# A change to a kernel

A Trainium2 kernel in raw Bass. Each change is traced through the code before it is run; then its result is given, and at the end why.

## The inputs

From the reference program:

~~~python
D_MODEL = 1024
BATCH = 1
SEQ = 256
DEPTH = 1
DEC_BATCH = 8
DEC_SEQ = 8
PAST_LEN = 2048
PAGE_SIZE = 128
D_MIX = D_MODEL
CONV_W = D_MIX // 2
CONV_GROUPS = 8
CONV_K = 3
LRU_W = D_MIX - CONV_W
LRU_HEADS = 8
LRU_HEAD_DIM = LRU_W // LRU_HEADS
LRU_CONV_K = 4
LRU_C = 8.0
N_EXPERTS = 32
TOP_K = 4
D_FF = D_MODEL
SWIGLU_LIMIT = 7.0
SWIGLU_ALPHA = 1.702
MOE_BLOCK = 128
LN_EPS = 1e-5
RMS_EPS = 1e-6
DEEPNORM_ALPHA = (2.0 * DEPTH) ** 0.25
DEEPNORM_BETA = (8.0 * DEPTH) ** -0.25
IN_COLS = 3 * CONV_W + 2 * LRU_W
kernel_name = "hybrid_conv_rglru_moe_decoder_step"
~~~

The reference program's inputs, by name, type and shape:

~~~text
x_prompt: float32 [1, 256, 1024]
x_sample: float32 [8, 8, 1024]
state_conv_a: float32 [1, 8, 2, 512]
state_conv_b: float32 [1, 8, 3, 512]
state_lru_h: float32 [1, 8, 512]
w_in: float32 [1, 1024, 2560]
conv_a_w: float32 [1, 3, 512]
conv_b_w: float32 [1, 4, 512]
conv_b_b: float32 [1, 512]
lru_wa: float32 [1, 8, 64, 64]
lru_ba: float32 [1, 512]
lru_wi: float32 [1, 8, 64, 64]
lru_bi: float32 [1, 512]
lru_lambda: float32 [1, 512]
gn_a: float32 [1, 512]
gn_b: float32 [1, 512]
w_out: float32 [1, 1024, 1024]
ln1_g: float32 [1, 1024]
ln1_b: float32 [1, 1024]
router_w: float32 [1, 1024, 32]
router_b: float32 [1, 32]
exp_w_gate: float32 [1, 32, 1024, 1024]
exp_b_gate: float32 [1, 32, 1024]
exp_w_up: float32 [1, 32, 1024, 1024]
exp_b_up: float32 [1, 32, 1024]
exp_w_down: float32 [1, 32, 1024, 1024]
exp_b_down: float32 [1, 32, 1024]
ln2_g: float32 [1, 1024]
ln2_b: float32 [1, 1024]
~~~

## The kernel

This version passes the check below. Parts that the changes do not touch are left out, as marked.

~~~python
import math
from contextlib import ExitStack
import concourse.bass as bass
from concourse import mybir
P = 128
D = 1024
CH = D // P
SEQ = 256
NB, DS = 8, 8
T = SEQ + NB * DS
TILES = [(0, 128), (128, 128), (256, 64)]
CW = 512
# ... lines 13 to 18 left out
NE, TOPK = 32, 4
UT = 64
MAXU = NE + T * TOPK // UT
TABW = MAXU + 1
# ... lines 23 to 29 stand in the diff
LRU_C = 8.0
GELU_A, GELU_B = 0.044715, math.sqrt(2.0 / math.pi)
ROW_WA, ROW_WB, ROW_CB, ROW_BA, ROW_BI, ROW_LAM, ROW_GA, ROW_GB = 0, 3, 7, 8, 9, 10, 11, 12
ROW_SA, ROW_SB, ROW_H0, ROWS = 13, 29, 53, 61
OUT_PA, OUT_PB, OUT_PH, OUT_SA, OUT_SB, OUT_SH, OUTS = 0, 2, 5, 6, 22, 46, 54
IN_GROUPS = [(3, 3), (4, 4), (2, 5), (0, 3), (1, 4)]
# ... lines 36 to 44 stand in the diff
        def sb(name, shape, dt=fp32):
            return ctx.enter_context(nc.sbuf_tensor(name, shape, dt))
        def sem(name):
            return ctx.enter_context(nc.semaphore(name))
        ring = sb("ring", [P, NSLOT, SLOTW])
        x = sb("x", [P, 3, D])
        xT = sb("xT", [P, CH, T])
        ident = sb("ident", [P, P])
        ones = sb("ones", [P, P])
# ... lines 54 to 66 stand in the diff
        ln_b = sb("ln_b", [P, D])
        stats = sb("stats", [P, 3, 12])
# ... lines 69 to 80 stand in the diff
        def carve(parts, *dims, dt=fp32):
            n = math.prod(dims)
            v = area[0:parts, at[0]:at[0] + n]
            at[0] += n
            assert at[0] <= AREA, at[0]
            if dt != fp32:
                v = v.bitcast(dt)
            if len(dims) == 2:
                v = v.rearrange("p (a b) -> p a b", b=dims[1])
            elif len(dims) == 3:
                v = v.rearrange("p (a b c) -> p a b c", b=dims[1], c=dims[2])
            return v
# ... lines 93 to 97 left out
        mult = carve(P, CT, OW)
# ... lines 99 to 110 left out
        rms = carve(P, 6)
        states = carve(P, CT, 64)
        states_out = carve(OUTS, CW)
# ... lines 114 to 120 stand in the diff
        top_f = carve(P, 3, TOPK)
        gates = carve(P, 3, TOPK)
        gsum = carve(P, 6)
        onehot = carve(P, 3, TOPK * NE)
        chosen_f = carve(P, 3, NE)
        more = carve(P, NE, T // UT - 1)
# ... lines 127 to 140 stand in the diff
        xTu = carve(P, HALF)
        hTu = carve(P, HALF)
        g_min = carve(P, HALF)
        up_clip = carve(P, HALF)
        sig = carve(P, HALF)
# ... lines 146 to 180 stand in the diff
        w_in_v = a["w_in"][0].rearrange("(c p) n -> p c n", p=P)
        w_out_v = a["w_out"][0].rearrange("(c p) n -> p c n", p=P)
        experts = [a["exp_w_gate"][0], a["exp_w_up"][0], a["exp_w_down"][0]]
        biases = [a["exp_b_gate"][0], a["exp_b_up"][0], a["exp_b_down"][0]]
        def slot_src(s, e):
            m = experts[s // 2]
            rows = m[e, (s % 2) * HALF:(s % 2 + 1) * HALF, :] if isinstance(e, int) else \
                m[bass.ds(e, 1), (s % 2) * HALF:(s % 2 + 1) * HALF, :].rearrange("o k n -> (o k) n")
            return rows.rearrange("(c p) n -> p c n", p=P)
        def slot(s):
            return ring[:, s, :].rearrange("p (c n) -> p c n", n=D)
        def sample_cols(v_, j):
            w_ = v_[:, j, S0:OW]
            return bass.AP(tensor=w_.tensor, offset=w_.offset, ap=[w_.ap[0], (SEG, NB), (1, DS)])
        @block.sync
# ... lines 196 to 202 stand in the diff
                    first_col += 2 * P
                    sp.dma_start(ring[:, s, :].rearrange("p (c n) -> p c n", n=CW)[:, :, 0:2 * P],
                                 w_in_v[:, :, g * CW:first_col]).then_inc(S["first_cols"], 16)
                if i == 1:
                    sp.wait_ge(S["params_in"], 16 * 11)
                sp.dma_start(ring[:, s, :].rearrange("p (c n) -> p c n", n=CW)[:, :, first_col - g * CW:CW],
                             w_in_v[:, :, first_col:(g + 1) * CW]).then_inc(slot_loaded[s], 16)
            for s in range(3):
                sp.dma_start(slot(s), slot_src(s, 0)).then_inc(slot_loaded[s], 16)
            for i, (g, s) in enumerate(IN_GROUPS[3:]):
                sp.wait_ge(S["proj_done"], CT * (i + 1))
                sp.dma_start(ring[:, s, :].rearrange("p (c n) -> p c n", n=CW),
                             w_in_v[:, :, g * CW:(g + 1) * CW]).then_inc(slot_loaded[s], 16)
            sp.wait_ge(S["proj_done"], 3 * CT)
            sp.dma_start(slot(5), w_out_v[:, CT:CH, :]).then_inc(slot_loaded[5], 16)
            sp.wait_ge(S["proj_done"], 4 * CT)
            sp.dma_start(slot(3), w_out_v[:, 0:CT, :]).then_inc(slot_loaded[3], 16)
# ... lines 220 to 228 stand in the diff
            sp.wait_ge(S["tab_ok"], 1)
            with sp.Fori(1, NE) as e:
                used = sp.value_load(units_through[0:1, bass.ds(e - 1, 1)], min_val=1, max_val=MAXU)
# ... lines 232 to 246 stand in the diff
        def _(pool):
            g = nc.gpsimd
            step = [0]
            def settle(ins):
                step[0] += 1
                ins.then_inc(S["pool_step"], 1)
                pool.wait_ge(S["pool_step"], step[0])
            settle(g.memset(ident[:, :], 0.0))
            g.affine_select(out=ident[:, :], in_=ident[:, :], compare_op=ALU.not_equal, fill=1.0, base=0,
                            pattern=[[-1, P]], channel_multiplier=1).then_inc(S["ident_ok"], 1)
            g.memset(ones[:, :], 1.0).then_inc(S["consts_ok"], 1)
            settle(g.memset(ones_bf[:, :], 1.0))
# ... lines 259 to 267 stand in the diff
                            base=UT - 1, pattern=[[-1, P]], channel_multiplier=UT).then_inc(S["consts_ok"], 1)
            settle(g.iota(iota_i[:, :], pattern=[[1, P]], base=0, channel_multiplier=0))
# ... lines 270 to 278 stand in the diff
                last = g.tensor_copy(
                    xl_pad[:, j, samples].rearrange("p (b s) -> p b s", s=SEG)[:, :, 0:3],
# ... lines 281 to 303 left out
            last.then_inc(S["states_ok"], 1)
            pool.wait_ge(S["ln1_in"], 32)
# ... lines 306 to 322 stand in the diff
                pool.dma_start(bias_rows[:, m, :], src).then_inc(S[s], 16)
            pool.wait_ge(S["states_dma"], 96)
# ... lines 325 to 368 stand in the diff
            step = [0]
            def settle(ins):
                step[0] += 1
                ins.then_inc(S["act_step"], 1)
                act.wait_ge(S["act_step"], step[0])
            for row, name, n in ((ROW_WA, "conv_a_w", 3), (ROW_WB, "conv_b_w", 4)):
                act.dma_start(params[row:row + n, :], a[name][0]).then_inc(S["params_in"], 16)
            for row, name in ((ROW_CB, "conv_b_b"), (ROW_BA, "lru_ba"), (ROW_BI, "lru_bi"), (ROW_LAM, "lru_lambda"),
                              (ROW_GA, "gn_a"), (ROW_GB, "gn_b")):
                act.dma_start(params[row:row + 1, :], a[name]).then_inc(S["params_in"], 16)
            act.dma_start(params[ROW_SA:ROW_SB, :], a["state_conv_a"][0].rearrange("b k c -> (b k) c"))\
                .then_inc(S["params_in"], 16)
            act.dma_start(params[ROW_SB:ROW_H0, :], a["state_conv_b"][0].rearrange("b k c -> (b k) c"))\
                .then_inc(S["params_in"], 16)
            act.dma_start(params[ROW_H0:ROWS, :], a["state_lru_h"][0]).then_inc(S["params_in"], 16)
            act.wait_ge(S["bd_zero"], 1)
            for dst, name in ((wa_bd, "lru_wa"), (wi_bd, "lru_wi")):
                for odd in range(2):
                    act.dma_start(dst[64 * odd:64 * odd + 64, :, 64 * odd:64 * odd + 64],
                                  a[name][0].rearrange("(j two) i o -> two i j o", two=2)[odd])\
                        .then_inc(S["gatew_in"], 16)
            act.dma_start(router_w[:, :, :], a["router_w"][0].rearrange("(c p) e -> p c e", p=P))\
                .then_inc(S["router_in"], 16)
            act.dma_start(router_b[:, :], a["router_b"].partition_broadcast(P).rearrange("p o n -> p (o n)"))\
                .then_inc(S["router_in"], 16)
            for v, name in ((ln_g, "ln1_g"), (ln_b, "ln1_b")):
                act.dma_start(v[:, :], a[name].partition_broadcast(P).rearrange("p o n -> p (o n)"))\
                    .then_inc(S["ln1_in"], 16)
            act.wait_ge(S["lam_abs"], 1)
            s_.activation(small[:, 1, :], small[:, 0, :], ACT.Exp, scale=-1.0).then_inc(S["lam_exp"], 1)
            act.wait_ge(S["lam_w"], 1)
            s_.activation(small[:, 3, :], small[:, 2, :], ACT.Ln).then_inc(S["lam_ln"], 1)
            for j in range(CT):
                act.wait_ge(S["proj_done"], j + 1)
                s_.copy(xl_pad[:, j, HIST:S0], bank[j][:, 0:SEQ])
                s_.copy(xl_pad[:, j, S0:FW].rearrange("p (b s) -> p b s", s=SEG)[:, :, HIST:SEG],
                        bank[j][:, SEQ:T].rearrange("p (b s) -> p b s", s=DS)).then_inc(S["xl_ok"], 1)
            for j in range(CT):
                act.wait_ge(S["proj_done"], CT + j + 1)
                s_.copy(gl[:, j, :], bank[j][:, 0:T]).then_inc(S["gl_ok"], 1)
# ... lines 409 to 413 left out
            for j in range(CT):
                act.wait_ge(S["proj_done"], 2 * CT + j + 1)
                s_.copy(gate_c[:, j, :], bank[j][:, 0:T]).then_inc(S["c_ok"], 1)
                gate_sigmoids(j)
            act.wait_ge(S["gelu_in"], 1)
            s_.activation(tmp[:, :, 0:T], tmp[:, :, 0:T], ACT.Tanh, scale=GELU_B).then_inc(S["gelu_t"], 1)
# ... lines 420 to 426 left out
            s_.activation(mult, mult, ACT.Sqrt).then_inc(S["mult_ok"], 1)
# ... lines 428 to 441 left out
            s_.activation(rms[0:UT, 2:3], rms[0:UT, 2:3], ACT.Sqrt).then_inc(S["rmsb_ok"], 1)
            act.wait_ge(S["plain_ok"], CT)
            s_.activation(tmp[:, :, 0:T], plain_a[:, :, 0:T], ACT.Square).then_inc(S["sqa_ok"], 1)
            act.wait_ge(S["rmsa_in"], 1)
            s_.activation(rms[:, 3:5], rms[:, 3:5], ACT.Sqrt)
            s_.activation(rms[0:UT, 5:6], rms[0:UT, 5:6], ACT.Sqrt).then_inc(S["rmsa_ok"], 1)
            act.wait_ge(S["states_psum"], 1)
            s_.copy(states_out, bank[6][0:OUTS, :]).then_inc(S["states_sb"], 1)
            act.wait_ge(S["states_sb"], 1)
            for name, col, n in (("prompt_conv_a", OUT_PA, 2), ("prompt_conv_b", OUT_PB, 3), ("prompt_lru_h", OUT_PH, 1),
                                 ("sample_conv_a", OUT_SA, 16), ("sample_conv_b", OUT_SB, 24),
                                 ("sample_lru_h", OUT_SH, 8)):
                dst = a[name][0]
                if "conv" in name:
                    dst = dst.rearrange("b k c -> (b k) c")
                act.dma_start(dst, states_out[col:col + n, :]).then_inc(S["states_dma"], 16)
            def x1t(t):
                act.wait_ge(S["x1t_psum"], t + 1)
# ... lines 460 to 465 left out
                last.then_inc(S["x1t_act"], 1)
            for t, (t0, n) in enumerate(TILES):
                act.wait_ge(S["var_ok"], t + 1)
                s_.activation(rstd[0:n, t:t + 1], rstd[0:n, t:t + 1], ACT.Sqrt).then_inc(S["rstd_ok"], 1)
                if t == 0:
                    act.wait_ge(S["shift_ok"], 1)
                    s_.activation(x[:, 0, :], x[:, 0, :], ACT.Identity, bias=shift[:, 0:1],
                                  scale=rstd[:, 0:1]).then_inc(S["norm_ok"], 1)
# ... lines 474 to 476 left out
            x1t(2)
            for t, (t0, n) in enumerate(TILES):
# ... lines 479 to 488 stand in the diff
            n_unit = act.value_load(units_through[0:1, NE - 1:NE], min_val=NE, max_val=MAXU)
# ... lines 490 to 509 stand in the diff
            v = nc.vector
            step = [0]
            def settle(ins):
                step[0] += 1
                ins.then_inc(S["dve_step"], 1)
                dve.wait_ge(S["dve_step"], step[0])
# ... lines 516 to 538 left out
            v.tensor_scalar(w, q, 1.0, None, ALU.add).then_inc(S["lam_w"], 1)
# ... lines 540 to 583 left out
            v.scalar_tensor_tensor(mult, tmp, 1.0, mult, ALU.add, ALU.mult).then_inc(S["one_m"], 1)
# ... lines 585 to 595 left out
            v.tensor_tensor_scan(h, decay.rearrange("p c w -> p (c w)"), drive.rearrange("p c w -> p (c w)"),
                                 0.0, ALU.mult, ALU.add).then_inc(S["h_ok"], 1)
# ... lines 598 to 632 left out
            def inv_rms_in(col, s):
# ... lines 634 to 637 left out
                v.reciprocal(rms[0:UT, col + 2:col + 3], rms[0:UT, col + 2:col + 3]).then_inc(S[s], 1)
# ... lines 639 to 644 left out
            def add_product(t, banks, col, s):
                n = TILES[t][1]
                for h_ in range(2):
                    src = banks[h_][0:n, :] if t < 2 else banks[h_][UT * h_:UT * h_ + UT, :]
# ... lines 649 to 653 left out
            for t in range(3):
                dve.wait_ge(S["lru_psum"], t + 1)
# ... lines 656 to 660 left out
            def moments(src, t, n, s):
                v.bn_stats(stats[0:n, t, 0:6], src[0:n, t, 0:512])
                settle(v.bn_stats(stats[0:n, t, 6:12], src[0:n, t, 512:1024]))
                settle(v.bn_aggr(mean_var[0:n, t, :], stats[0:n, t, :].rearrange("p (a b) -> p a b", b=6)))
                settle(v.tensor_scalar(rstd[0:n, t:t + 1], mean_var[0:n, t, 1:2], LN_EPS, None, ALU.add))
                v.reciprocal(rstd[0:n, t:t + 1], rstd[0:n, t:t + 1]).then_inc(S[s], 1)
            def offset():
                v.scalar_tensor_tensor(shift[:, 0:1], mean_var[:, 0, 0:1], -1.0, rstd[:, 0:1],
                                       ALU.mult, ALU.mult).then_inc(S["shift_ok"], 1)
            def affine(dst, t, n, centred, root, s):
                v.scalar_tensor_tensor(dst[0:n, t, :], dst[0:n, t, :], mean_var[0:n, t, 0:1], ln_g[0:n, :],
                                       ALU.subtract, ALU.mult).then_inc(S[centred], 1)
                dve.wait_ge(S[centred], t)
                dve.wait_ge(S[root], t + 1)
                v.scalar_tensor_tensor(dst[0:n, t, :], dst[0:n, t, :], rstd[0:n, t:t + 1], ln_b[0:n, :],
                                       ALU.mult, ALU.add).then_inc(s, 1)
            dve.wait_ge(S["ln1_in"], 32)
            def residual(t):
                n = TILES[t][1]
                dve.wait_ge(S["out_psum"], t + 1)
                dve.wait_ge(S["lru_left"], t + 1)
                add_product(t, [bank[i] for i in CONV_BANKS[t]], 3, "resid_ok")
                dve.wait_ge(S["resid_ok"], t + 1)
                moments(x, t, n, "var_ok")
            def best_experts(t):
                n = TILES[t][1]
                dve.wait_ge(S["logit_psum"], t + 1)
                settle(v.tensor_tensor(logits[0:n, t, :], bank[LOGIT_BANKS[t]][0:n, 0:NE], router_b[0:n, :], ALU.add))
                settle(v.max(top_v[0:n, t, :], logits[0:n, t, :]))
                v.tensor_scalar(gsum[0:n, t:t + 1], top_v[0:n, t, 0:1], -1.0, None, ALU.mult).then_inc(S["top_ok"], 1)
                settle(v.max_index(top_i[0:n, t, :].bitcast(u32), top_v[0:n, t, :], logits[0:n, t, :]))
                settle(v.tensor_copy(top_f[0:n, t, :], top_i[0:n, t, 0:TOPK].bitcast(u32)))
                hot = onehot[0:n, t, :].rearrange("p (k e) -> p k e", e=NE)
                settle(v.tensor_tensor(hot, iota_e[0:n, :].unsqueeze(1).to_broadcast([n, TOPK, NE]),
                                       top_f[0:n, t, :].unsqueeze(2).to_broadcast([n, TOPK, NE]), ALU.is_equal))
                settle(v.reduce_sum(chosen_f[0:n, t, :], hot.rearrange("p k e -> p e k"), AX.X))
                v.tensor_copy(chosen[0:n, t, :], chosen_f[0:n, t, :]).then_inc(S["chosen_ok"], 1)
            def normed_gates(t):
                n = TILES[t][1]
                dve.wait_ge(S["exp_ok"], t + 1)
                settle(v.reciprocal(gsum[0:n, 3 + t:4 + t], gsum[0:n, 3 + t:4 + t]))
                settle(v.tensor_scalar(gates[0:n, t, :], gates[0:n, t, :], gsum[0:n, 3 + t:4 + t], None, ALU.mult))
# ... lines 703 to 708 stand in the diff
            residual(1)
            affine(x, 1, P, "centred_ok", "rstd_ok", x1_ok[1])
            residual(2)
            affine(x, 2, UT, "centred_ok", "rstd_ok", x1_ok[2])
            dve.wait_ge(S["router_in"], 32)
            best_experts(0)
            best_experts(1)
            normed_gates(0)
            best_experts(2)
            dve.wait_ge(S["rank_psum"], 1)
            counts = bank[6][:, 3 * NE:4 * NE]
            settle(v.tensor_tensor(more, counts.unsqueeze(2).to_broadcast([P, NE, T // UT - 1]),
# ... lines 721 to 797 stand in the diff
                                               ident[0:n, 0:n])
                last.then_inc(S["xt_psum"], 1)
            pe.wait_ge(S["xt_dve"], 3)
            def by_channel():
                pe.wait_ge(S["params_in"], 16 * 11)
# ... lines 803 to 822 left out
            for gi, (g, s) in enumerate(IN_GROUPS):
                seen[s] += 1
                w = ring[:, s, :].rearrange("p (c n) -> p c n", n=CW)
                for j in range(CT):
                    if gi == 0 and j == 0:
                        pe.wait_ge(S["first_cols"], 16)
# ... lines 829 to 839 left out
                    if gi == 2:
                        if j == 0:
# ... lines 842 to 848 stand in the diff
                sides = [(h_, c) for h_ in range(2) for c in range(CT)] if t < 2 else \
                    [(h_, c) for c in range(CT) for h_ in range(2)]
                for h_, c in sides:
                    out = bank[banks[h_]][0:n, :] if t < 2 else bank[banks[h_]][UT * h_:UT * h_ + UT, :]
                    last = mm(out, mixT[:, grp * CT + c, t0:t0 + n], slot(s)[:, c, h_ * 512:(h_ + 1) * 512],
# ... lines 854 to 858 left out
            for t in range(3):
# ... lines 860 to 864 left out
                out_product(t, LRU_BANKS[t], 1, 5).then_inc(S["lru_psum"], 1)
            pe.wait_ge(slot_loaded[3], 48)
            for t in range(3):
                if t:
                    pe.wait_ge(S["lru_left"], (None, 1, 3)[t])
                out_product(t, CONV_BANKS[t], 0, 3).then_inc(S["out_psum"], 1)
                if t == 0:
                    pe.wait_ge(S["states_ok"], 1)
                    pe.wait_ge(S["lru_left"], 2)
# ... lines 874 to 877 left out
            pe.wait_ge(S["router_in"], 32)
            def x1t(t):
                t0, n = TILES[t]
                pe.wait_ge(x1_ok[t], 1)
# ... lines 882 to 885 left out
                last.then_inc(S["x1t_psum"], 1)
            def router(t):
                t0, n = TILES[t]
                pe.wait_ge(S["x1t_act"], t + 1)
# ... lines 890 to 892 left out
                last.then_inc(S["logit_psum"], 1)
# ... lines 894 to 900 left out
            pe.wait_ge(S["chosen_ok"], 3)
            for t, (t0, n) in enumerate(TILES):
                for t2 in range(t):
                    mm(bank[6][:, t * NE:(t + 1) * NE], ones_bf[:, :], chosen[:, t2, :],
                       start=t2 == 0, stop=False)
                mm(bank[6][:, t * NE:(t + 1) * NE], earlier_bf[0:n, :], chosen[0:n, t, :],
                   start=t == 0, stop=True)
            for t, (t0, n) in enumerate(TILES):
# ... lines 909 to 935 stand in the diff
            with pe.Fori(0, n_unit) as u:
                e = pe.value_load(unit_expert[0:1, bass.ds(u, 1)], min_val=0, max_val=NE - 1)
                def product(b, m, left, s):
                    for hf in range(2):
                        pe.wait_ge(slot_loaded[2 * m + hf], e * 16 + 16 * (PRIOR[2 * m + hf] + 1))
                        w = slot(2 * m + hf)
                        for c in range(4):
                            lhsT = left[:, c * P + hf * UT:c * P + hf * UT + UT]
                            end = hf == 1 and c == 3
                            for side in range(2):
                                last = mm(bank[b][side * UT:(side + 1) * UT, :], lhsT,
                                          w[:, c, side * HALF:(side + 1) * HALF], start=False, stop=end,
                                          skip_group_check=True)
# ... lines 949 to 951 left out
                def biased(b, m):
                    return mm(bank[b][:, :], half_sel[:, :], bias_rows[:, m, :], start=True, stop=False,
                              skip_group_check=True)
                pe.wait_ge(S["xu_ok"], u + 1)
                pe.wait_ge(S["gu_bias_in"], u * 32 + 32)
# ... lines 957 to 974 stand in the diff
        "ln2_g", "ln2_b"]
_OUTS = [("y_prompt", (1, SEQ, D)), ("y_sample", (NB, DS, D)), ("prompt_conv_a", (1, 1, 2, CW)),
# ... lines 977 to 993 left out
~~~

## The check

Each version is built for the chip and then run in the instruction-level simulator with its race detector on. The run must end, and the outputs must be finite and agree with the reference within bounds. A version can fail by a data race, a semaphore race, a deadlock, NaN or inf, wrong values, a read of memory that it has not written, or a refusal by the build. The simulator fills memory that was never written with NaN and refuses most reads of bytes that still belong to an earlier tile.

## Change 1, to the kernel above

~~~diff
--- before.py
+++ after.py
@@ -23,7 +23,6 @@
 HALF = D // 2
 SLOTW = 4 * D
 NSLOT = 6
-EMPTY = 65536.0
 ALPHA = 2.0 ** 0.25
 LIMIT, SWISH = 7.0, 1.702
 LN_EPS, RMS_EPS = 1e-5, 1e-6
@@ -36,9 +35,10 @@
 LRU_BANKS = [(4, 5), (6, 1), (0, 0)]
 CONV_BANKS = [(2, 3), (4, 5), (0, 0)]
 LOGIT_BANKS = [1, 7, 3]
+SUM_BANKS = [(5, 6), (7, 4), (1, 1)]
 PRIOR = [0, 0, 0, 3, 2, 2]
 def hybrid_layer(nc, a):
-    fp32, bf16, fp16 = mybir.dt.float32, mybir.dt.bfloat16, mybir.dt.float16
+    fp32, bf16 = mybir.dt.float32, mybir.dt.bfloat16
     i32, u32 = mybir.dt.int32, mybir.dt.uint32
     ALU, ACT, AX = mybir.AluOpType, mybir.ActivationFunctionType, mybir.AxisListType
     with ExitStack() as ctx:
@@ -54,13 +54,12 @@
         ones_bf = sb("ones_bf", [P, P], bf16)
         earlier_bf = sb("earlier_bf", [P, P], bf16)
         half_sel = sb("half_sel", [2, P])
-        half_off = sb("half_off", [P, 1])
         iota_i = sb("iota_i", [P, P], i32)
         iota_e = sb("iota_e", [P, NE])
-        iota_u = sb("iota_u", [P, TABW])
+        unit_base = sb("unit_base", [P, TABW])
         unit_steps = sb("unit_steps", [P, T // UT - 1])
         iota_s = sb("iota_s", [P, UT])
-        tok_val = sb("tok_val", [P, 3])
+        part_1 = sb("part_1", [P, 1])
         router_w = sb("router_w", [P, CH, NE])
         router_b = sb("router_b", [P, NE])
         ln_g = sb("ln_g", [P, D])
@@ -69,12 +68,8 @@
         mean_var = sb("mean_var", [P, 3, 2])
         rstd = sb("rstd", [P, 3])
         shift = sb("shift", [P, 3])
-        unit_rows = sb("unit_rows", [P, TABW], i32)
-        unit_gate = sb("unit_gate", [P, TABW])
         unit_expert = sb("unit_expert", [1, TABW], i32)
         units_through = sb("units_through", [1, NE], i32)
-        rows_g = sb("rows_g", [P, 1], i32)
-        rows_s = sb("rows_s", [P, 1], i32)
         AREA = 15600
         area = sb("area", [P, AREA])
         at = [0]
@@ -114,7 +109,7 @@
         mixer_end = at[0]
         mixT = sb("mixT", [P, CH, T])
         at[0] = 0
-        scaled = carve(P, 3, D)
+        total = carve(P, 3, D)
         logits = carve(P, 3, NE)
         top_v = carve(P, 3, 8)
         top_i = carve(P, 3, 8)
@@ -127,14 +122,12 @@
         n_more = carve(P, NE)
         ends = carve(P, NE + 1)
         pos = carve(P, 3, NE)
+        place = carve(P, 3, NE)
+        gate_of = carve(P, 3, NE)
+        member = carve(P, 3, UT)
+        gated = carve(P, 3, P)
+        spread = carve(P, T)
         picked = carve(P, 3, TOPK * NE)
-        place = carve(P, 3, TOPK)
-        slot_f = carve(P, 3, TOPK)
-        unit_f = carve(P, 3, TOPK)
-        slot_hot = carve(P, 3 * TOPK, P)
-        unit_gates = carve(P, 3 * TOPK, TABW)
-        in_unit = carve(P, 3 * TOPK, TABW)
-        row_f = carve(P, TABW)
         ended = carve(P, NE)
         expert_col = carve(P, 1)
         x_rows = carve(P, HALF)
@@ -146,35 +139,24 @@
         hid = carve(P, HALF)
         y_rows = carve(P, HALF)
         bias_rows = carve(2, 3, HALF)
-        place_i = sb("place_i", [P, 3, TOPK], i32)
-        slot_i = sb("slot_i", [P, 3, TOPK], i32)
-        unit_i = sb("unit_i", [P, 3, TOPK], i32)
         chosen = sb("chosen", [P, 3, NE], bf16)
-        slot_hot16 = sb("slot_hot16", [P, 3 * TOPK, P], fp16)
-        unit_tokens = sb("unit_tokens", [P, 3 * TOPK, TABW], fp16)
-        final = ring[:, 0, 0:3 * D].rearrange("p (t n) -> p t n", n=D)
         bank = [ctx.enter_context(nc.psum_tensor(f"bank{i}", [P, 512], fp32)) for i in range(8)]
-        x1_rows = nc.dram_tensor("x1_rows", [2 * T, HALF], fp32).ap()
-        acc_rows = nc.dram_tensor("acc_rows", [2 * T, HALF], fp32).ap()
-        def tokens(dram, t):
-            first_tok, n = TILES[t]
-            return dram[2 * first_tok:2 * (first_tok + n), :].rearrange("(t h) n -> t (h n)", h=2)
         S = {n: sem(n) for n in (
-            "x_in first_cols params_in gatew_in router_in ln1_in ln2_in acc_written "
+            "first_cols params_in gatew_in router_in ln1_in ln2_in "
             "ident_ok consts_ok pads_ok bd_zero hist_ok "
             "xt_psum xt_dve xt_act chan_psum chan_ok lam_abs lam_exp lam_w lam_ln lam_ok "
             "proj_done xl_ok gl_ok c_ok bank_dve plain_ok xc_ok gates_psum sig_ok gelu_in gelu_t ath_ok one_m mult_ok "
             "x_scaled h_ok sqb_ok rmsb_psum rmsb_in rmsb_ok yb_ok conv_ok gained_ok sqa_ok rmsa_psum rmsa_in rmsa_ok "
             "cv_ok states_ok states_psum states_sb states_dma "
-            "lru_psum lru_left out_psum resid_ok centred_ok var_ok rstd_ok shift_ok norm_ok scaled_ok x1_dma "
-            "x1t_psum x1t_act logit_psum top_ok exp_ok chosen_ok rank_psum "
-            "hot16_ok tokens_ok hot_ok vals_ok tab_psum gate_tab_psum expert_col_ok expert_psum unit_gate_ok rows_ok tab_ok "
-            "rows_zero gath_idx gathered scat_idx gu_bias_in gu_bias_used down_bias_in down_bias_used "
+            "lru_psum lru_left out_psum resid_ok centred_ok var_ok rstd_ok shift_ok norm_ok scaled_ok "
+            "x1t_psum x1t_act logit_psum top_ok exp_ok chosen_ok zero_ok rank_psum "
+            "expert_col_ok expert_psum tab_ok gu_bias_in gu_bias_used down_bias_in down_bias_used "
             "gate_done gate_free up_done up_free sig_done glu_ok hid_ok "
-            "xu_psum xu_ok hu_psum hu_ok y_done y_ok "
+            "member_ok gathered rows_ok xu_psum xu_ok hu_psum hu_ok y_done y_ok "
+            "gated_ok spread_psum spread_ok combined total_ok "
             "ln2_centred ln2_var ln2_rstd ln2_norm out_dma dve_step act_step pool_step").split()}
         slot_loaded = [sem(f"slot_loaded{i}") for i in range(NSLOT)]
-        x1_ok, acc_in, ln2_ok = ([sem(f"{n}{t}") for t in range(3)] for n in ("x1_ok", "acc_in", "ln2_ok"))
+        x_in, x1_ok, ln2_ok = ([sem(f"{n}{t}") for t in range(3)] for n in ("x_in", "x1_ok", "ln2_ok"))
         half_used = [sem(f"half_used{m}") for m in range(3)]
         product_done = ["gate_done", "up_done", "y_done"]
         block = ctx.enter_context(nc.Block())
@@ -196,7 +178,7 @@
         def _(sp):
             for t, (t0, n) in enumerate(TILES):
                 src = a["x_prompt"][0, t0:t0 + n, :] if t < 2 else a["x_sample"].rearrange("b s d -> (b s) d")
-                sp.dma_start(x[0:n, t, :], src).then_inc(S["x_in"], 16)
+                sp.dma_start(x[0:n, t, :], src).then_inc(x_in[t], 16)
             for i, (g, s) in enumerate(IN_GROUPS[:3]):
                 first_col = g * CW
                 if i == 0:
@@ -220,9 +202,8 @@
             for s, done, count in ((4, "proj_done", 5 * CT), (5, "lru_psum", 3), (3, "out_psum", 3)):
                 sp.wait_ge(S[done], count)
                 sp.dma_start(slot(s), slot_src(s, 0)).then_inc(slot_loaded[s], 16)
-            for t, (t0, n) in enumerate(TILES):
+            for t in range(3):
                 sp.wait_ge(x1_ok[t], 1)
-                sp.dma_start(tokens(x1_rows, t), x[0:n, t, :]).then_inc(S["x1_dma"], 16)
             for v, name in ((ln_g, "ln2_g"), (ln_b, "ln2_b")):
                 sp.dma_start(v[:, :], a[name].partition_broadcast(P).rearrange("p o n -> p (o n)"))\
                     .then_inc(S["ln2_in"], 16)
@@ -232,15 +213,11 @@
                 for s in range(NSLOT):
                     sp.wait_ge(half_used[s // 2] if s % 2 == 0 else S[product_done[s // 2]], used)
                     sp.dma_start(slot(s), slot_src(s, e)).then_inc(slot_loaded[s], 16)
-            n_unit = sp.value_load(units_through[0:1, NE - 1:NE], min_val=NE, max_val=MAXU)
-            sp.wait_ge(S["acc_written"], n_unit * 16 + 48)
-            for t, (t0, n) in enumerate(TILES):
-                sp.dma_start(final[0:n, t, :], tokens(acc_rows, t)).then_inc(acc_in[t], 16)
             for t in (1, 2, 0):
                 t0, n = TILES[t]
                 sp.wait_ge(ln2_ok[t], 1)
                 dst = a["y_prompt"][0, t0:t0 + n, :] if t < 2 else a["y_sample"].rearrange("b s d -> (b s) d")
-                sp.dma_start(dst, final[0:n, t, :]).then_inc(S["out_dma"], 16)
+                sp.dma_start(dst, total[0:n, t, :]).then_inc(S["out_dma"], 16)
             sp.wait_ge(S["out_dma"], 48)
             sp.wait_ge(S["states_dma"], 96)
         @block.gpsimd
@@ -259,9 +236,6 @@
             g.affine_select(out=earlier_bf[:, :], in_=ones_bf[:, :], compare_op=ALU.is_gt, fill=0.0, base=0,
                             pattern=[[1, P]], channel_multiplier=-1).then_inc(S["consts_ok"], 1)
             pool.wait_ge(S["consts_ok"], 2)
-            settle(g.affine_select(out=half_off[:, :], in_=ones[:, 0:1], compare_op=ALU.is_ge, fill=0.0, base=-UT,
-                                   pattern=[[0, 1]], channel_multiplier=1))
-            g.tensor_scalar(half_off[:, :], half_off[:, :], -2.0, None, ALU.add).then_inc(S["consts_ok"], 1)
             settle(g.affine_select(out=half_sel[:, :], in_=ones[0:2, :], compare_op=ALU.is_ge, fill=0.0,
                                    base=0, pattern=[[1, P]], channel_multiplier=-UT))
             g.affine_select(out=half_sel[:, :], in_=half_sel[:, :], compare_op=ALU.is_ge, fill=0.0,
@@ -270,9 +244,10 @@
             g.tensor_copy(iota_e[:, :], iota_i[:, 0:NE]).then_inc(S["consts_ok"], 1)
             g.tensor_copy(iota_s[:, :], iota_i[:, 0:UT]).then_inc(S["consts_ok"], 1)
             g.tensor_scalar(unit_steps[:, :], iota_i[:, 1:T // UT], UT, None, ALU.mult).then_inc(S["consts_ok"], 1)
-            settle(g.tensor_copy(iota_u[:, :], iota_i[:, 0:TABW]))
-            settle(g.iota(iota_i[:, 0:3], pattern=[[P, 3]], base=1, channel_multiplier=1))
-            g.tensor_copy(tok_val[:, :], iota_i[:, 0:3]).then_inc(S["consts_ok"], 1)
+            settle(g.iota(iota_i[:, 0:TABW], pattern=[[UT, TABW]], base=1, channel_multiplier=0))
+            settle(g.tensor_copy(unit_base[:, :], iota_i[:, 0:TABW]))
+            settle(g.iota(iota_i[:, 0:1], pattern=[[1, 1]], base=1, channel_multiplier=1))
+            g.tensor_copy(part_1[:, :], iota_i[:, 0:1]).then_inc(S["consts_ok"], 1)
             pool.wait_ge(S["chan_ok"], 1)
             samples = slice(S0, FW)
             for j in range(CT):
@@ -306,17 +281,6 @@
             pool.wait_ge(S["norm_ok"], 1)
             settle(g.tensor_tensor(x[:, 0, :], x[:, 0, :], ln_g[:, :], ALU.mult))
             g.tensor_tensor(x[:, 0, :], x[:, 0, :], ln_b[:, :], ALU.add).then_inc(x1_ok[0], 1)
-            for t, (t0, n) in enumerate(TILES):
-                pool.wait_ge(x1_ok[t], 1)
-                g.tensor_scalar(scaled[0:n, t, :], x[0:n, t, :], ALPHA, None, ALU.mult).then_inc(S["scaled_ok"], 1)
-                pool.wait_ge(S["scaled_ok"], t + 1)
-                pool.dma_start(tokens(acc_rows, t), scaled[0:n, t, :]).then_inc(S["acc_written"], 16)
-            g.memset(x_rows, 0.0).then_inc(S["rows_zero"], 1)
-            bound = pool.to_reg(2 * T - 1)
-            def gather(rows):
-                g.indirect_dma_start(out=x_rows, out_offset=None, in_=x1_rows[:, :],
-                                     in_offset=bass.IndirectOffsetOnAxis(ap=rows.bitcast(u32), axis=0),
-                                     bounds_check=bound, oob_is_err=False).then_inc(S["gathered"], 16)
             def bias_load(e, m, s):
                 src = biases[m][e, :].rearrange("(h n) -> h n", h=2) if isinstance(e, int) else \
                     biases[m][bass.ds(e, 1), :].rearrange("o (h n) -> (o h) n", h=2)
@@ -325,44 +289,23 @@
             bias_load(0, 0, "gu_bias_in")
             bias_load(0, 1, "gu_bias_in")
             bias_load(0, 2, "down_bias_in")
-            pool.wait_ge(S["x1_dma"], 48)
-            pool.wait_ge(S["rows_zero"], 1)
-            pool.wait_ge(S["rows_ok"], 1)
-            gather(unit_rows[:, 0:1])
             pool.wait_ge(S["tab_ok"], 1)
             n_unit = pool.value_load(units_through[0:1, NE - 1:NE], min_val=NE, max_val=MAXU)
             with pool.Fori(0, n_unit) as u:
-                u2 = pool.to_reg(u + 2)
-                pool.wait_ge(S["gathered"], u * 16 + 16)
-                g.tensor_copy(rows_g[:, :], unit_rows[:, bass.ds(u + 1, 1)]).then_inc(S["gath_idx"], 1)
-                pool.wait_ge(S["x1_dma"], 48)
-                pool.wait_ge(S["gath_idx"], u + 1)
-                pool.wait_ge(S["xu_psum"], u + 1)
-                gather(rows_g[:, 0:1])
                 e = pool.value_load(unit_expert[0:1, bass.ds(u + 1, 1)], min_val=0, max_val=NE - 1)
+                pool.wait_ge(S["tab_ok"], 1)
                 pool.wait_ge(S["gu_bias_used"], u + 1)
                 bias_load(e, 0, "gu_bias_in")
                 bias_load(e, 1, "gu_bias_in")
-                pool.wait_ge(S["x1_dma"], 48)
+                pool.wait_ge(S["tab_ok"], 1)
                 pool.wait_ge(S["down_bias_used"], u + 1)
                 bias_load(e, 2, "down_bias_in")
-                pool.wait_ge(S["acc_written"], u * 16 + 48)
-                g.tensor_copy(rows_s[:, :], unit_rows[:, bass.ds(u, 1)]).then_inc(S["scat_idx"], 1)
-                pool.wait_ge(S["x1_dma"], 48)
-                pool.wait_ge(S["scat_idx"], u + 1)
-                pool.wait_ge(S["y_ok"], u2)
-                g.indirect_dma_start(out=acc_rows[:, :],
-                                     out_offset=bass.IndirectOffsetOnAxis(ap=rows_s[:, 0:1].bitcast(u32), axis=0),
-                                     in_=y_rows, in_offset=None, bounds_check=bound, oob_is_err=False,
-                                     compute_op=ALU.add).then_inc(S["acc_written"], 16)
-            pool.wait_ge(S["gathered"], n_unit * 16 + 16)
             pool.wait_ge(S["gu_bias_in"], n_unit * 32 + 32)
             pool.wait_ge(S["down_bias_in"], n_unit * 16 + 16)
-            pool.wait_ge(S["acc_written"], n_unit * 16 + 48)
             pool.wait_ge(S["ln2_in"], 32)
             pool.wait_ge(S["ln2_norm"], 1)
-            settle(g.tensor_tensor(final[:, 0, :], final[:, 0, :], ln_g[:, :], ALU.mult))
-            g.tensor_tensor(final[:, 0, :], final[:, 0, :], ln_b[:, :], ALU.add).then_inc(ln2_ok[0], 1)
+            settle(g.tensor_tensor(total[:, 0, :], total[:, 0, :], ln_g[:, :], ALU.mult))
+            g.tensor_tensor(total[:, 0, :], total[:, 0, :], ln_b[:, :], ALU.add).then_inc(ln2_ok[0], 1)
         @block.scalar
         def _(act):
             s_ = nc.scalar
@@ -479,10 +422,11 @@
                 act.wait_ge(S["top_ok"], t + 1)
                 s_.activation(gates[0:n, t, :], top_v[0:n, t, 0:TOPK], ACT.Exp, bias=gsum[0:n, t:t + 1],
                               accum_out=gsum[0:n, 3 + t:4 + t]).then_inc(S["exp_ok"], 1)
-            act.wait_ge(S["hot16_ok"], 1)
-            s_.copy(slot_hot16[:, :, UT:P], slot_hot16[:, :, 0:UT]).then_inc(S["hot16_ok"], 1)
-            act.wait_ge(S["hot16_ok"], 2)
-            s_.copy(slot_hot, slot_hot16[:, :, :]).then_inc(S["hot_ok"], 1)
+            for t, (t0, n) in enumerate(TILES):
+                act.wait_ge(x1_ok[t], 1)
+                s_.mul(total[0:n, t, :], x[0:n, t, :], ALPHA).then_inc(S["scaled_ok"], 1)
+            act.wait_ge(S["gathered"], 1)
+            s_.copy(x_rows, bank[3][:, :]).then_inc(S["rows_ok"], 1)
             act.wait_ge(S["xu_psum"], 1)
             s_.copy(xTu, bank[3][:, :]).then_inc(S["xu_ok"], 1)
             act.wait_ge(S["tab_ok"], 1)
@@ -490,20 +434,22 @@
             with act.Fori(0, n_unit) as u:
                 act.wait_ge(S["gate_free"], u + 2)
                 s_.activation(sig, g_min, ACT.Sigmoid, scale=SWISH).then_inc(S["sig_done"], 1)
+                act.wait_ge(S["spread_psum"], u + 1)
+                s_.copy(spread, bank[5][:, 0:T]).then_inc(S["spread_ok"], 1)
+                act.wait_ge(S["gathered"], u + 2)
+                s_.copy(x_rows, bank[3][:, :]).then_inc(S["rows_ok"], 1)
                 act.wait_ge(S["hu_psum"], u + 1)
                 s_.copy(hTu, bank[4][:, :]).then_inc(S["hu_ok"], 1)
+                act.wait_ge(S["y_done"], u + 1)
+                s_.copy(y_rows, bank[2][:, :]).then_inc(S["y_ok"], 1)
                 act.wait_ge(S["xu_psum"], u + 2)
                 s_.copy(xTu, bank[3][:, :]).then_inc(S["xu_ok"], 1)
-                act.wait_ge(S["y_done"], u + 1)
-                act.wait_ge(S["acc_written"], u * 16 + 48)
-                s_.activation(y_rows, bank[2][:, :], ACT.Copy, scale=unit_gate[:, bass.ds(u, 1)])\
-                    .then_inc(S["y_ok"], 1)
             for t, (t0, n) in enumerate(TILES):
                 act.wait_ge(S["ln2_var"], t + 1)
                 s_.activation(rstd[0:n, t:t + 1], rstd[0:n, t:t + 1], ACT.Sqrt).then_inc(S["ln2_rstd"], 1)
                 if t == 0:
                     act.wait_ge(S["shift_ok"], 2)
-                    s_.activation(final[:, 0, :], final[:, 0, :], ACT.Identity, bias=shift[:, 0:1],
+                    s_.activation(total[:, 0, :], total[:, 0, :], ACT.Identity, bias=shift[:, 0:1],
                                   scale=rstd[:, 0:1]).then_inc(S["ln2_norm"], 1)
         @block.vector
         def _(dve):
@@ -703,6 +649,7 @@
             residual(0)
             v.memset(ends[:, 0:1], 0.0)
             v.memset(gates[UT:P, 2, :], 0.0)
+            v.memset(chosen_f[UT:P, 2, :], 0.0)
             settle(v.memset(onehot[UT:P, 2, :], 0.0))
             dve.wait_ge(S["rstd_ok"], 1)
             offset()
@@ -721,77 +668,80 @@
                                    unit_steps[:, :].unsqueeze(1).to_broadcast([P, NE, T // UT - 1]), ALU.is_gt))
             settle(v.reduce_sum(n_more, more, AX.X))
             settle(v.tensor_tensor_scan(ends[:, 1:NE + 1], n_more, ones[:, 0:NE], 0.0, ALU.add, ALU.add))
+            v.tensor_copy(units_through[:, :], ends[0:1, 1:NE + 1])
+            v.tensor_scalar(ended, ends[:, 1:NE + 1], part_1[:, 0:1], None, ALU.is_lt)
             settle(v.scalar_tensor_tensor(pos, ends[:, 0:NE].unsqueeze(1).to_broadcast([P, 3, NE]), float(UT),
                                           bank[6][:, 0:3 * NE].rearrange("p (t e) -> p t e", e=NE),
                                           ALU.mult, ALU.add))
+            v.reduce_sum(expert_col, ended, AX.X).then_inc(S["expert_col_ok"], 1)
+            settle(v.scalar_tensor_tensor(place, pos, 1.0, chosen_f, ALU.add, ALU.mult))
+            def members(e, u):
+                for t in range(3):
+                    last = v.tensor_scalar(member[:, t, :], iota_s[:, :], unit_base[:, u], place[:, t, e],
+                                           ALU.add, ALU.is_equal)
+                last.then_inc(S["member_ok"], 1)
+            def gated_members(e):
+                for t in range(3):
+                    last = v.tensor_scalar(gated[:, t, :].rearrange("p (h s) -> p h s", h=2),
+                                           member[:, t, :].unsqueeze(1).to_broadcast([P, 2, UT]),
+                                           gate_of[:, t, e], None, ALU.mult)
+                last.then_inc(S["gated_ok"], 1)
+            members(slice(0, 1), slice(0, 1))
+            normed_gates(1)
+            normed_gates(2)
             picks = picked.rearrange("p t (k e) -> p t k e", e=NE)
             settle(v.tensor_tensor(picks, onehot.rearrange("p t (k e) -> p t k e", e=NE),
-                                   pos.unsqueeze(2).to_broadcast([P, 3, TOPK, NE]), ALU.mult))
-            settle(v.reduce_sum(place, picks, AX.X))
-            settle(v.tensor_copy(place_i[:, :, :], place))
-            v.tensor_scalar(slot_i[:, :, :], place_i[:, :, :], UT - 1, None, ALU.bitwise_and)
-            settle(v.tensor_scalar(unit_i[:, :, :], place_i[:, :, :], UT.bit_length() - 1, None,
-                                   ALU.logical_shift_right))
-            v.tensor_copy(slot_f, slot_i[:, :, :])
-            settle(v.tensor_copy(unit_f, unit_i[:, :, :]))
-            v.tensor_tensor(slot_hot16[:, :, 0:UT], iota_s[:, :].unsqueeze(1).to_broadcast([P, 3 * TOPK, UT]),
-                            slot_f.rearrange("p t k -> p (t k)").unsqueeze(2).to_broadcast([P, 3 * TOPK, UT]),
-                            ALU.is_equal).then_inc(S["hot16_ok"], 1)
-            settle(v.tensor_tensor(in_unit, iota_u[:, :].unsqueeze(1).to_broadcast([P, 3 * TOPK, TABW]),
-                                   unit_f.rearrange("p t k -> p (t k)").unsqueeze(2)
-                                   .to_broadcast([P, 3 * TOPK, TABW]), ALU.is_equal))
-            v.tensor_tensor(unit_tokens[:, :, :].rearrange("p (t k) u -> p t k u", k=TOPK),
-                            in_unit.rearrange("p (t k) u -> p t k u", k=TOPK),
-                            tok_val[:, :].unsqueeze(2).unsqueeze(3).to_broadcast([P, 3, TOPK, TABW]), ALU.mult)\
-                .then_inc(S["tokens_ok"], 1)
-            dve.wait_ge(S["tab_psum"], 1)
-            settle(v.tensor_scalar(row_f, bank[7][:, 0:TABW], 0.0, EMPTY, ALU.is_equal, ALU.mult))
-            settle(v.scalar_tensor_tensor(row_f, bank[7][:, 0:TABW], 2.0, row_f, ALU.mult, ALU.add))
-            v.tensor_scalar(unit_rows[:, :], row_f, half_off[:, 0:1], None, ALU.add).then_inc(S["rows_ok"], 1)
-            normed_gates(1)
-            normed_gates(2)
-            v.tensor_tensor(unit_gates, in_unit,
-                            gates.rearrange("p t k -> p (t k)").unsqueeze(2).to_broadcast([P, 3 * TOPK, TABW]),
-                            ALU.mult).then_inc(S["vals_ok"], 1)
-            v.tensor_copy(units_through[:, :], ends[0:1, 1:NE + 1])
-            settle(v.tensor_scalar(ended, ends[:, 1:NE + 1], tok_val[:, 0:1], None, ALU.is_lt))
-            v.reduce_sum(expert_col, ended, AX.X).then_inc(S["expert_col_ok"], 1)
-            dve.wait_ge(S["gate_tab_psum"], 1)
-            v.tensor_copy(unit_gate[:, :], bank[1][:, 0:TABW]).then_inc(S["unit_gate_ok"], 1)
+                                   gates.unsqueeze(3).to_broadcast([P, 3, TOPK, NE]), ALU.mult))
+            settle(v.reduce_sum(gate_of, picks.rearrange("p t k e -> p t e k"), AX.X))
+            dve.wait_ge(S["member_ok"], 1)
+            gated_members(slice(0, 1))
             dve.wait_ge(S["expert_psum"], 1)
-            dve.wait_ge(S["unit_gate_ok"], 1)
-            v.tensor_scalar(unit_expert[:, :], bank[2][0:1, 0:TABW], float(NE - 1), None, ALU.min)\
+            v.tensor_scalar(unit_expert[:, :], bank[7][0:1, 0:TABW], float(NE - 1), None, ALU.min)\
                 .then_inc(S["tab_ok"], 1)
             dve.wait_ge(S["tab_ok"], 1)
+            dve.wait_ge(S["scaled_ok"], 3)
             dve.sem_inc(S["gate_free"], 1)
-            dve.sem_inc(S["up_free"], 1)
-            dve.sem_inc(S["y_ok"], 1)
+            dve.sem_inc(S["total_ok"], 1)
             n_unit = dve.value_load(units_through[0:1, NE - 1:NE], min_val=NE, max_val=MAXU)
             with dve.Fori(0, n_unit) as u:
+                e = dve.value_load(unit_expert[0:1, bass.ds(u + 1, 1)], min_val=0, max_val=NE - 1)
                 dve.wait_ge(S["gate_done"], u + 1)
                 v.tensor_scalar(g_min, bank[0][:, :], LIMIT, None, ALU.min).then_inc(S["gate_free"], 1)
+                members(bass.ds(e, 1), bass.ds(u + 1, 1))
+                dve.wait_ge(S["spread_psum"], u + 1)
+                dve.wait_ge(S["member_ok"], u + 2)
+                gated_members(bass.ds(e, 1))
                 dve.wait_ge(S["sig_done"], u + 1)
                 v.tensor_tensor(g_min, g_min, sig, ALU.mult).then_inc(S["glu_ok"], 1)
                 dve.wait_ge(S["up_done"], u + 1)
                 v.tensor_scalar(up_clip, bank[1][:, :], LIMIT, -LIMIT, ALU.min, ALU.max).then_inc(S["up_free"], 1)
-                dve.wait_ge(S["up_free"], u + 2)
+                dve.wait_ge(S["up_free"], u + 1)
                 dve.wait_ge(S["glu_ok"], u + 1)
                 v.scalar_tensor_tensor(hid, up_clip, 1.0, g_min, ALU.add, ALU.mult).then_inc(S["hid_ok"], 1)
+                for t, (t0, n) in enumerate(TILES):
+                    dve.wait_ge(S["combined"], u * 3 + t + 1)
+                    for h_ in range(2):
+                        b = bank[SUM_BANKS[t][h_]]
+                        src = b[0:n, :] if t < 2 else b[UT * h_:UT * h_ + UT, :]
+                        cols = slice(h_ * HALF, (h_ + 1) * HALF)
+                        last = v.tensor_tensor(total[0:n, t, cols], src, total[0:n, t, cols], ALU.add)
+                last.then_inc(S["total_ok"], 1)
             dve.wait_ge(S["ln2_in"], 32)
             for t, (t0, n) in enumerate(TILES):
-                dve.wait_ge(acc_in[t], 16)
-                moments(final, t, n, "ln2_var")
+                if t == 0:
+                    dve.wait_ge(S["total_ok"], n_unit + 1)
+                moments(total, t, n, "ln2_var")
                 if t == 0:
                     dve.wait_ge(S["ln2_rstd"], 1)
                     offset()
                 else:
-                    affine(final, t, n, "ln2_centred", "ln2_rstd", ln2_ok[t])
+                    affine(total, t, n, "ln2_centred", "ln2_rstd", ln2_ok[t])
         @block.tensor
         def _(pe):
             mm = nc.tensor.matmul
             pe.wait_ge(S["ident_ok"], 1)
-            pe.wait_ge(S["x_in"], 48)
             for t, (t0, n) in enumerate(TILES):
+                pe.wait_ge(x_in[t], 16)
                 for c in range(CH):
                     b, col = (2 * t + c // 4, (c % 4) * P) if t < 2 else (4, c * n)
                     last = nc.tensor.transpose(bank[b][:, col:col + n], x[0:n, t, c * P:(c + 1) * P],
@@ -842,7 +792,7 @@
                             pe.wait_ge(S["gatew_in"], 64)
                         gate_products(j)
                     if gi == 4 and j == 1:
-                        pe.wait_ge(S["consts_ok"], 8)
+                        pe.wait_ge(S["consts_ok"], 7)
                         sum_squares(0, "sqb_ok", "rmsb_psum")
             def out_product(t, banks, grp, s):
                 t0, n = TILES[t]
@@ -909,27 +859,23 @@
                 last = mm(bank[6][:, 3 * NE:4 * NE], ones_bf[0:n, :], chosen[0:n, t, :],
                           start=t == 0, stop=t == 2)
             last.then_inc(S["rank_psum"], 1)
-            def table(b, hot, values, s):
+            def gather():
                 for t, (t0, n) in enumerate(TILES):
-                    for k in range(TOPK):
-                        i = t * TOPK + k
-                        last = mm(bank[b][:, 0:TABW], hot[0:n, i, :], values[0:n, i, :],
-                                  start=i == 0, stop=i == 3 * TOPK - 1)
-                last.then_inc(S[s], 1)
-            pe.wait_ge(S["hot16_ok"], 2)
-            pe.wait_ge(S["tokens_ok"], 1)
-            table(7, slot_hot16, unit_tokens, "tab_psum")
-            pe.wait_ge(S["hot_ok"], 1)
-            pe.wait_ge(S["vals_ok"], 1)
-            table(1, slot_hot, unit_gates, "gate_tab_psum")
-            pe.wait_ge(S["expert_col_ok"], 1)
-            mm(bank[2][0:1, 0:TABW], expert_col[0:TABW, :], ident[0:TABW, 0:TABW], start=True, stop=True)\
-                .then_inc(S["expert_psum"], 1)
+                    for side in range(2):
+                        last = mm(bank[3][side * UT:(side + 1) * UT, :], member[0:n, t, :],
+                                  x[0:n, t, side * HALF:(side + 1) * HALF], start=t == 0, stop=t == 2,
+                                  skip_group_check=True)
+                last.then_inc(S["gathered"], 1)
             def transposed(b, src, s):
                 for c in range(4):
                     last = nc.tensor.transpose(bank[b][:, c * P:(c + 1) * P], src[:, c * P:(c + 1) * P], ident[:, :])
                 last.then_inc(S[s], 1)
-            pe.wait_ge(S["gathered"], 16)
+            pe.wait_ge(S["member_ok"], 1)
+            gather()
+            pe.wait_ge(S["expert_col_ok"], 1)
+            mm(bank[7][0:1, 0:TABW], expert_col[0:TABW, :], ident[0:TABW, 0:TABW], start=True, stop=True)\
+                .then_inc(S["expert_psum"], 1)
+            pe.wait_ge(S["rows_ok"], 1)
             transposed(3, x_rows, "xu_psum")
             pe.wait_ge(S["tab_ok"], 1)
             n_unit = pe.value_load(units_through[0:1, NE - 1:NE], min_val=NE, max_val=MAXU)
@@ -957,18 +903,32 @@
                 pe.wait_ge(S["gate_free"], u + 1)
                 biased(0, 0)
                 product(0, 0, xTu, "gate_done")
-                pe.wait_ge(S["up_free"], u + 1)
+                pe.wait_ge(S["total_ok"], u + 1)
+                pe.wait_ge(S["gated_ok"], u + 1)
+                for t, (t0, n) in enumerate(TILES):
+                    last = nc.tensor.transpose(bank[5][:, t0:t0 + n], gated[0:n, t, :], ident[0:n, 0:n])
+                last.then_inc(S["spread_psum"], 1)
                 biased(1, 1).then_inc(S["gu_bias_used"], 1)
                 product(1, 1, xTu, "up_done")
                 pe.wait_ge(S["down_bias_in"], u * 16 + 16)
-                pe.wait_ge(S["y_ok"], u + 1)
+                pe.wait_ge(S["member_ok"], u + 2)
+                gather()
                 biased(2, 2).then_inc(S["down_bias_used"], 1)
                 pe.wait_ge(S["hid_ok"], u + 1)
                 transposed(4, hid, "hu_psum")
                 pe.wait_ge(S["hu_ok"], u + 1)
                 product(2, 2, hTu, "y_done")
-                pe.wait_ge(S["gathered"], u * 16 + 32)
+                pe.wait_ge(S["rows_ok"], u + 2)
                 transposed(3, x_rows, "xu_psum")
+                pe.wait_ge(S["spread_ok"], u + 1)
+                pe.wait_ge(S["y_ok"], u + 1)
+                for t, (t0, n) in enumerate(TILES):
+                    for h_ in range(2):
+                        b = bank[SUM_BANKS[t][h_]]
+                        last = mm(b[0:n, :] if t < 2 else b[UT * h_:UT * h_ + UT, :],
+                                  spread[UT * h_:UT * h_ + UT, t0:t0 + n], y_rows[UT * h_:UT * h_ + UT, :],
+                                  start=True, stop=True, skip_group_check=True)
+                    last.then_inc(S["combined"], 1)
 _INS = ["x_prompt", "x_sample", "state_conv_a", "state_conv_b", "state_lru_h", "w_in", "conv_a_w", "conv_b_w",
         "conv_b_b", "lru_wa", "lru_ba", "lru_wi", "lru_bi", "lru_lambda", "gn_a", "gn_b", "w_out", "ln1_g", "ln1_b",
         "router_w", "router_b", "exp_w_gate", "exp_b_gate", "exp_w_up", "exp_b_up", "exp_w_down", "exp_b_down",
~~~

### Trace

1. The diff in order:
   - EMPTY and fp16 go. SUM_BANKS = [(5,6),(7,4),(1,1)] appears.
   - half_off, iota_u, tok_val, unit_rows, unit_gate and rows_g/s go. unit_base [P,53] and part_1 appear.
   - The area is re-carved with total, place, gate_of, member, gated and spread.
   - DRAM x1_rows and acc_rows go. x_in becomes three semaphores, and S gains zero_ok, member_ok, gated_ok, spread_psum, spread_ok, combined and total_ok.
   - SP drops the row stores and reloads. Pool drops the indirect DMAs.
   - ACT scales x into total and copies x_rows, spread and y_rows.
   - DVE builds member and gated and sums into total.
   - PE gathers into bank 3, transposes gated into bank 5 and combines into SUM_BANKS.

2. Constants. T = 320, so MAXU = 32 + 20 = 52 and TABW = 53. The consts_ok increments are now ones 1, earlier_bf 2, half_sel 3, iota_e 4, iota_s 5, unit_steps 6, part_1 7. PE waits for 7, which agrees. unit_base is settled before part_1, so the seventh increment covers it. The printed lines show no DVE wait on consts_ok to order it after these constants. The PE wait that feeds the rmsb chain is the visible candidate.

3. Pool reuse of iota_i. `unit_steps` reads `iota_i[:, 1:T // UT]`, then `settle(g.iota(iota_i[:, 0:TABW]...` writes it with no wait between. The old order had `settle(g.tensor_copy(iota_u...))` before the rewrite. Is the write able to overtake the reads? Both instructions use the same partitions, and by the Trainium skill's GPSIMD page core k starts N+1 only after finishing its own share of N. Its warning concerns partitions that another core wrote, which is not the case here. The values are safe on the chip. Whether a detector objects to this write after a read is a residual risk.

4. Carving. Up to pos the end is 4015. Then place 4111, gate_of 4207, member 4399, gated 4783, spread 5103, picked 5487, ended 5519, expert_col 5520, x_rows 6032, y_rows end 9616, bias_rows end 11152, below 15600. The old end was 12961. Could a mixer buffer still be live under a moved one? Pool writes bias_rows after norm_ok (which needs out_psum 1 and so mixT) and after `states_dma` 96. DVE and ACT write after x1 and chosen results. Mixer readers are finished by then on the printed lines.

5. Placement arithmetic. pos = 64·ends + rank, and place = (pos+1)·chosen_f. A member is `iota_s + unit_base[u]` = s + 64u + 1, equal exactly when pos = 64u + s. Unchosen experts give 0, which never matches. Tile 2, partitions 64..127: chosen_f, gates and onehot are all zeroed by memset before use, and bank 6 is written on all 128 rows. part_1 is p+1, the value tok_val[:,0:1] held, so expert_col counts as before. ended is read only after the later settled pos instruction.

6. Gather, u = 0. PE waits member_ok 1. Each side writes bank3[64·side:64·side+64] from member[0:n,t,:] (K = n, 64 columns) and x half `side`. start at t = 0 clears separate quadrants per side, so neither clears the other. Bank 3 held tile 2's logits, and DVE read them before it wrote member. x holds x1, whose x1_ok PE waited for in x1t. ACT copies at gathered 1, and PE transposes at rows_ok 1.

7. Loop counts, trip u = 0:
   - gate_free is 1 from sem_inc. gate_done 1 lets DVE write g_min and members(1), giving member_ok 2.
   - PE needs total_ok 1 (sem_inc) and gated_ok 1 (before the loop), then spread_psum 1.
   - DVE then writes gated for unit 1, giving gated_ok 2.
   - PE gathers at member_ok 2, giving gathered 2. ACT gives rows_ok 2.
   - hid_ok 1, hu_ok 1 and y_done 1 follow, then the x_rows transpose, then spread_ok 1 and y_ok 1, then combined 1, 2, 3. DVE raises total_ok to 2.

   Trip u = 10 needs total_ok 11, gated_ok 11, member_ok 12, rows_ok 12, combined 31..33. The last trip, at most u = 51, reads unit_expert[52] and unit_base[52], inside 53 columns. The final wait is n_unit + 1, exactly the total raised.

8. Could the engines block one another? ACT's order is sig, spread, x_rows, hTu, y_rows, xTu. PE produces gate, spread, gather, hu, y, xu and waits y_ok only after issuing the xu transpose. Past gate_done, DVE's spread_psum wait depends only on total_ok and gated_ok raised before this trip. No cycle appears.

9. Reuse. member(u+1) overwrites what gather(u) read: gate_done u+1 follows that gather on PE, whose matmuls complete in order. gated is rewritten after spread_psum. x_rows is rewritten after xu_psum u+1. spread and y_rows are rewritten after PE increments that follow the previous combine. y_ok u+1 before combine also protects bank 2 from the next bias.

10. Banks. Bank 1 served up: hid_ok implies up_free, so tile 2's combine may write it. The next bias is behind total_ok. Bank 5 is read into spread before combine, by spread_ok. Bank 4 was read before hu_ok. Bank 7's expert row was read before tab_ok. Bank 3 is rewritten only after xu_ok u+1. While DVE reads 5 and 6, PE writes 7 and 4, then 1.

11. Combine operands. spread[64h:64h+64] and y_rows[64h:64h+64] share their start partition. Transposing gated [n,128] gives gate rows for both halves. Tile 2 puts both row tiles in bank 1. Do they collide? Outputs are partitions 0-63 and 64-127, different quadrants. The Trainium skill's PSUM page measured the collision for one bank × quadrant, though it quotes a broader vendor warning about row tiles in one bank. This stays a small doubt.

12. total. ACT fills it after x1_ok, and DVE waits scaled_ok 3 before adding. Trips are separated through total_ok and the PE chain. Padding slots give finite y times gate 0. The tile 2 sum uses one PSUM and one SBUF input, so it is legal. LN2 uses total throughout, and SP sends it after ln2_ok.

13. Forecast: no certain fault is found. The riskiest new access is combine into banks 1, 4 and 5, closed by `pe.wait_ge(S["total_ok"], u + 1)` with hid_ok, hu_ok and spread_ok. The remaining doubts are the iota_i rewrite and row tiles in bank 1. A pass is expected.

Verdict before the run: it passes the check (chance of passing: 69 in 100).

### Result

The version failed with a data race.

~~~text
RaceCondition: Single-core race (core 0)
WRITE(iota_i) without proper synchronization with prior op READ(iota_i) which is Pool instruction #14, but this WRITE is only synchronized with Pool instructions through #13.
Prior Instruction I-150 :  PL TensorCopy wait:S[pool_step]>=4 out=[dt.float32@iota_e_set:[[32, 128], [1, 32]]] in=[dt.int32@iota_i_set:[[128, 128], [1, 32]]]  update:S[consts_ok]++1
Current Instruction I-153 :  PL Iota out=[dt.int32@iota_i_set:[[128, 128], [1, 53]]] pattern=[[64, 53]] base=1 channel_multiplier=0  update:S[pool_step]++1
~~~

## Trying a fix

Step 3 named this rewrite but left it as a residual risk. I-153 writes `iota_i` synchronized only through Pool #13, while #14 (I-150, the `iota_e` copy) and the `iota_s` and `unit_steps` reads are uncovered. A wait for `consts_ok` 6 covers all three.

~~~diff
--- before.py
+++ after.py
@@ -245,4 +245,5 @@
             g.tensor_copy(iota_s[:, :], iota_i[:, 0:UT]).then_inc(S["consts_ok"], 1)
             g.tensor_scalar(unit_steps[:, :], iota_i[:, 1:T // UT], UT, None, ALU.mult).then_inc(S["consts_ok"], 1)
+            pool.wait_ge(S["consts_ok"], 6)
             settle(g.iota(iota_i[:, 0:TABW], pattern=[[UT, TABW]], base=1, channel_multiplier=0))
             settle(g.tensor_copy(unit_base[:, :], iota_i[:, 0:TABW]))
~~~

The sixth `consts_ok` increment belongs to `unit_steps`, the last reader before the rewrite, and all six come earlier on Pool, so the wait can end. The seventh comes after it, and the wait of PE for 7 stands. The later rewrite already follows the settled `unit_base` copy. The remaining risk is a fault hidden so far, in the loop or in the row tiles of bank 1; a pass is likelier. Chance of passing: 77 in 100.

The patched version failed with a data race.

~~~text
RaceCondition: Single-core race (core 0)
WRITE(area) without proper synchronization with prior op READ(area) which is Pool instruction #34, but this WRITE is only synchronized with Pool instructions through #28.
Prior Instruction I-177 :  PL TensorCopy wait:S[h_ok]>=1 out=[dt.float32@area_set+14059:[[15600, 128], [64, 4]]] in=[dt.float32@area_set+3031:[[15600, 128], [344, 4]]] 
Current Instruction I-667 : DVE Memset out=[dt.float32@area_set+1002094:[[15600, 64], [1, 32]]] mode=Const constant=0 
~~~

### A second try, on top of the first

The `iota_i` race is gone; a second fault that it hid now shows. Pool #34 (I-177) copies after `h_ok` from `area` columns 3031, 3375, 3719 and 4063. The DVE memset I-667 starts at 1002094 = 64 · 15600 + 3694 and zeroes 32 columns on partitions 64 to 127: `chosen_f[UT:P, 2, :]`, carved from 3630, plus 2 · 32. Column 3719 lies in it, and DVE is synchronized only through Pool #28. The change added this memset right after `residual(0)`. With the carving kept, a repair must order it after the Pool copies and before `place` reads it. After `rank_psum` this holds: PE waits in `x1t` for `x1_ok[0]`, which Pool raises behind those copies. The neighbouring memsets cover 3236 to 3239 and 3502 to 3629, which miss the four columns.

~~~diff
--- before.py
+++ after.py
@@ -651,5 +651,4 @@
             v.memset(ends[:, 0:1], 0.0)
             v.memset(gates[UT:P, 2, :], 0.0)
-            v.memset(chosen_f[UT:P, 2, :], 0.0)
             settle(v.memset(onehot[UT:P, 2, :], 0.0))
             dve.wait_ge(S["rstd_ok"], 1)
@@ -665,4 +664,5 @@
             best_experts(2)
             dve.wait_ge(S["rank_psum"], 1)
+            v.memset(chosen_f[UT:P, 2, :], 0.0)
             counts = bank[6][:, 3 * NE:4 * NE]
             settle(v.tensor_tensor(more, counts.unsqueeze(2).to_broadcast([P, NE, T // UT - 1]),
~~~

At `rank_psum` DVE has seen the work of Pool, ACT and PE on the mixer buffers, and the settled steps that follow complete the memset before `place` reads it. It touches partitions 64 to 127 of tile 2 only, which no `reduce_sum` into `chosen_f` writes. No count or wait changes. What remains is another overlay in the moved carvings, or a fault in the unit loop, that these two stops hid. Chance of passing: 77 in 100.

The patched version passed the check.

The run confirms that the two edits together end both stops; it was in the simulator, not on a chip. The moved memset cures the second fault and adds no wait. The first edit adds a wait that only the race detector needs, so on that fault it quiets the check and cures nothing that a chip would meet. "The neighbouring memsets cover 3236 to 3239 and 3502 to 3629" omits `ends[:, 0:1]`, column 3886, which also misses the four columns. These memsets still run without a wait for Pool's state copies. The source line of I-177 is among the left-out Pool lines, so its place ahead of `x1_ok[0]` is inferred; the passing run agrees with it.

## Why change 1 failed

Two rules decide the case. The first comes from the first message: the race detector wants a wait or an explicit drain between Pool reads and a later Pool write of the same bytes. Before the change, `settle(g.tensor_copy(iota_u[:, :], ...))` supplied it, since its wait on a later Pool instruction covered the reads. On the chip, by the Trainium skill's GPSIMD page, a core starts N+1 after finishing its share of N. These operands start at partition 0 and cover 128 partitions, so each core reads its own rows before it overwrites them. Only the checker objects there.

The second comes from the second message: a new write into reused `area` columns must be ordered after the earlier buffer's last access to those same columns, also when another engine made it. Before the change none of the memsets after `residual(0)` touched these bytes. Nothing printed orders `residual(0)` after Pool's state copies, and two engines have no order without a semaphore. A chip could therefore hand those copies zeros.

The trace in hindsight. Step 3 found the exact place of the first fault and even noted that the `iota_u` copy used to stand between. Its chip argument holds. The error was letting that argument outweigh a check that includes a race detector. The Pool code wraps same-engine dependencies in `settle` and has `pool.wait_ge(S["consts_ok"], 2)` before `ones` is used, which showed that issue order was not being relied on.

Step 4 is false where it says that DVE writes after x1 and chosen results. `v.memset(chosen_f[UT:P, 2, :], 0.0)` ran straight after `residual(0)`, before those results, as did the `ends`, `gates` and `onehot` memsets beside it. Its sentence that the mixer readers are finished by then is false too: Pool's copy I-177 was still unordered against this write. Step 5 named the zeroing but checked only that it came before use, not what the columns held earlier.

The step 11 doubt about two row tiles in bank 1 concerns lines that the patched version keeps. Their effect on a chip is not run.

To carry over. When a change removes a settled instruction between reads of a scratch buffer and its next write on Pool, check that some wait or explicit drain still covers those reads. The race detector wants one even where the Q7 cores' own order makes the overwrite safe. When a change adds or moves a write to a reused area, compute its columns and check that every engine's accesses to the earlier buffer in those columns are ordered before it.
